# A change to a kernel

A Trainium2 kernel in raw Bass. Each change is traced through the code before it is run; then its result is given, and at the end why.

## The inputs

From the reference program:

~~~python
D_MODEL = 1024
BATCH = 1
SEQ = 512
DEPTH = 1
HEAD_DIM = 64
A_HEADS = 8
A_Q_RANK = 256
A_V_LATENT = 128
IDX_HEADS = 8
IDX_DIM = 64
B_HEADS = 8
D_FF = 2816
MAX_TOPK = 256
Q_BLOCK = 128
ROPE_THETA = 10000.0
EPS = 1e-6
A_WIDTH = A_HEADS * HEAD_DIM
B_WIDTH = B_HEADS * HEAD_DIM
IN_SPLITS = (A_Q_RANK, HEAD_DIM, A_V_LATENT, IDX_DIM, IDX_HEADS,
             B_WIDTH, B_WIDTH, B_WIDTH, D_MODEL, D_MODEL)
IN_COLS = sum(IN_SPLITS)
RET_HEADS = 8
RET_DK = 64
RET_DV = 128
DN_HEADS = 8
DN_DK = 128
DN_DV = 128
CHUNK = 128
SHORT_CONV = 4
FFN_CONV = 3
ROPE_BASE = 10000.0
GN_EPS = 1e-5
RET_QK = RET_HEADS * RET_DK
RET_V = RET_HEADS * RET_DV
DN_QK = DN_HEADS * DN_DK
DN_V = DN_HEADS * DN_DV
SPLITS = (RET_QK, RET_QK, RET_V, RET_V, DN_QK, DN_QK, DN_V, DN_V, DN_HEADS, DN_HEADS, D_MODEL, D_MODEL)
D_IN = sum(SPLITS)
DN_CONV_CH = 2 * DN_QK + DN_V
_drawn_inputs = setup_inputs
def setup_inputs(seed=0):
    out = dict(first_inputs(seed))
    for name, value in second_inputs(seed + 1).items():
        if name != "x":
            out[name + "_2"] = value
    return out
def setup_inputs(seed=0):
    import zlib
    import numpy as np
    out = dict(_drawn_inputs(seed))
    spreads = {}
    factors = {'g_ffn1': 3.939,
     'g_mix': 3.41,
     'g_cq': 6.108,
     'g_q_a': 8.0,
     'g_k_a': 8.0,
     'g_ffn2': 5.961,
     'ret_norm_g_2': 31.368,
     'dn_norm_g_2': 34.552,
     'ffn_conv_b_2': 64.0,
     'g_mix_2': 4.381,
     'g_ffn_2': 8.0}
    for name, (base, spread) in spreads.items():
        noise = np.random.default_rng([zlib.crc32(name.encode()), seed]).standard_normal(out[name].shape)
        drawn = base * np.exp(spread * noise) if base else spread * noise
        out[name] = __import__('jax').numpy.asarray(drawn.astype(out[name].dtype))
    for name, factor in factors.items():
        out[name] = (out[name] * factor).astype(out[name].dtype)
    return out
~~~

## The kernel

This version passes the check below. Parts that the changes do not touch are left out, as marked.

~~~python
import functools
import itertools
import math
import numpy as np
import concourse.bass as bass
from concourse import mybir
F32 = mybir.dt.float32
F32R = mybir.dt.float32r
I32 = mybir.dt.int32
ALU = mybir.AluOpType
ACT = mybir.ActivationFunctionType
AX = mybir.AxisListType
P = 128
T = 512
NT = T // P
D = 1024
KD = D // P
FF = 2816
KF = FF // P
HALF = 256
STEPS = FF // HALF
# ... lines 22 to 27 left out
NAMES = ['x', 'positions', 'g_ffn1', 'w1_gate', 'w1_up', 'w1_down', 'g_mix', 'w_in', 'g_cq', 'w_uq_a', 'w_q_idx',
# ... lines 29 to 32 left out
def two_blocks_kernel(nc, A, out):
# ... lines 34 to 42 left out
    def sem(name):
        return nc.alloc_semaphore(name)
# ... lines 45 to 47 left out
    xT = at("xT", [P, KD, T])
    h_hi = at("h_hi", [P, KD, T], F32R)
    h_lo = at("h_lo", [P, KD, T], F32R)
    work = at("work", [P, 4096])
    vecs = at("vecs", [P, 4, P])
    ident = at("ident", [P, P])
    ones = at("ones", [P, P])
# ... lines 55 to 57 left out
    wi_raw = at("wi_raw", [P, KD, 8])
# ... lines 59 to 61 left out
    rstat = at("rstat", [P, 64])
    eps_c, one_c = stat[:, 52:53], stat[:, 53:54]
    SCOPE = sb_next[0]
    assert SCOPE % LINE == 0
    PS = nc.alloc_psum_tensor("PS", [P, 8, 512], F32)
    G_FFN1, G_MIX, G_FFN2, G_MIX2, G_FFNB, G_RET, G_DN, G_CQ = 0, 8, 16, 24, 32, 40, 48, 49
    N_ROWS0 = 51
    def gain(base, k):
        return vecs[:, 0, base + k:base + k + 1]
    counts = [("up0", 22), ("dn0", 22), ("mid1", 10), ("merge1", 12), ("wout", 8), ("up1", 22), ("dn1", 22),
              ("ret", 12), ("merge2a", 4), ("dn", 24), ("merge2b", 4), ("wo", 8), ("up2", 22), ("dn2", 22)]
    U = {}
# ... lines 74 to 77 left out
    w_in = [sem("w_in0"), sem("w_in1")]
    w_hi = sem("w_hi")
    w_lo = sem("w_lo")
    w_used = sem("w_used")
    e_in, e_hi, e_lo = [sem("e_in0"), sem("e_in1")], sem("e_hi"), sem("e_lo")
# ... lines 83 to 85 left out
    dve_step, act_step, pool_step = sem("dve_step"), sem("act_step"), sem("pool_step")
    count = {"d": 0, "a": 0, "p": 0}
    def dve_link(ins):
        count["d"] += 1
        ins.then_inc(dve_step, 1)
        nc.vector.wait_ge(dve_step, count["d"])
# ... lines 92 to 99 left out
    def load(sp, u, slot, pieces):
        if not isinstance(u, int) or u >= 2:
            sp.wait_ge(w_lo, u - 1)
        for dst, src in pieces:
            sp.dma_start(dst, src).then_inc(w_in[slot], 16)
    def panel(sp, u, w, k0, nk, c0):
        dst = raw[:, u % 2, 0:nk * 512].rearrange("p (k c) -> p k c", k=nk)
        src = w[k0 * P:(k0 + nk) * P, c0:c0 + 512].rearrange("(k p) c -> p k c", p=P)
        h = nk // 2
        load(sp, u, u % 2, [(dst[:, 0:h], src[:, 0:h]), (dst[:, h:nk], src[:, h:nk])])
    def panel_parts(w, s, k0, c0):
        dst = raw[:, s, :].rearrange("p (k c) -> p k c", k=4)
        src = w[k0 * P:(k0 + 4) * P, c0:c0 + 512].rearrange("(k p) c -> p k c", p=P)
        return [(dst[:, k:k + 1], src[:, k:k + 1]) for k in range(4)]
    def up_parts(wg, wu, s):
        dst = raw[:, s, :].rearrange("p (k c) -> p k c", k=4)
        parts = []
        for k in (0, 2):
            for j, (w, c0) in enumerate((wg, wu)):
# ... lines 119 to 129 left out
    def early_pool(pool, stage):
        for s in range(2):
            pool.wait_ge(e_hi, 2 * EARLY.index(stage) + s + 1)
            pool.tensor_tensor(wl[:, s, EH], raw[:, s, EH], wh[:, s, EH].bitcast(F32), ALU.subtract).then_inc(e_lo, 1)
    def await_early(pe, stage):
        pe.wait_ge(e_lo, 2 * EARLY.index(stage) + 2)
    def round_unit(act, u, slot, half_u, size=2048):
        act.wait_ge(w_in[slot], 32 * (half_u + 1))
        if not isinstance(u, int) or u >= 2:
            act.wait_ge(w_used, u - 1)
        nc.scalar.activation(wh[:, slot, 0:size], raw[:, slot, 0:size], ACT.Copy).then_inc(w_hi, 1)
# ... lines 141 to 143 left out
    def lo_unit(pool, u, slot, size=2048):
        pool.wait_ge(w_hi, u + 1)
        for c in range(0, size, 1024):
            part = slice(c, c + 1024)
            ins = nc.gpsimd.tensor_tensor(wl[:, slot, part], raw[:, slot, part], wh[:, slot, part].bitcast(F32), ALU.subtract)
        ins.then_inc(w_lo, 1)
    def los(pool, u, n, size=2048):
        for j in range(u, u + n):
            lo_unit(pool, j, j % 2, size)
    def mm3(dst, sh, sl, mh, ml, start, stop):
# ... lines 154 to 166 stand in the diff
                    asides[4 * k + m]()
        ins.then_inc(w_used, 1)
        return ins
    def unit_N(pe, u, bank, k0, nk, sh, sl, first, last, ready=None, free=None, asides={}):
        pe.wait_ge(w_lo, u + 1)
        W, L = (x[:, u % 2, 0:nk * 512].rearrange("p (k c) -> p k c", k=nk) for x in (wh, wl))
        for k in range(nk):
            if ready:
                pe.wait_ge(ready[0], ready[1] + k0 + k + 1)
            for t in range(NT):
                a, b = sh[:, k0 + k, t * P:(t + 1) * P], sl[:, k0 + k, t * P:(t + 1) * P]
                dst = PS[:, bank + t, :]
                if free and k == 0:
                    pe.wait_ge(free[0], free[1] + t + 1)
                nc.tensor.matmul(dst, a, W[:, k, :], start=first and k == 0, stop=False)
                nc.tensor.matmul(dst, a, L[:, k, :], start=False, stop=False)
                ins = nc.tensor.matmul(dst, b, W[:, k, :], start=False, stop=last and k == nk - 1)
                if 4 * k + t in asides:
                    asides[4 * k + t]()
        ins.then_inc(w_used, 1)
        return ins
    crow = at("crow", [P, 4, P], offset=SCOPE)
    xnat = at("xnat", [P, NT, D], offset=SCOPE + 2048)
    posi = at("posi", [P, 2 * NT], I32, offset=SCOPE + 2048 + 16384)
# ... lines 191 to 195 left out
    consts_in, x_in, consts_set, crow_T, vecs_set, x_T, angles_set = (
        sem(s) for s in ("consts_in", "x_in", "consts_set", "crow_T", "vecs_set", "x_T", "angles_set"))
    x_ready = sem("x_ready")
    wi_set = sem("wi_set")
    N_CONST_DMAS = 12
    late_in, x_in2 = sem("late_in"), sem("x_in2")
    def start_act_queue(act):
        rows = [(0, G_FFN1, 'g_ffn1', KD), (0, G_MIX, 'g_mix', KD), (0, G_FFN2, 'g_ffn2', KD),
                (0, G_MIX2, 'g_mix_2', KD), (0, G_FFNB, 'g_ffn_2', KD), (0, G_RET, 'ret_norm_g_2', KD),
                (0, G_DN, 'dn_norm_g_2', 1), (0, G_CQ, 'g_cq', 2)]
        for tile, row, name, n in rows:
            act.dma_start(crow[row:row + n, tile, :], A[name][0].rearrange("(k p) -> k p", p=P)).then_inc(consts_in, 16)
        act.dma_start(crow[0:96, 1, :], A['dn_conv_w_2'][0].rearrange("w (k p) -> (w k) p", p=P)).then_inc(consts_in, 16)
# ... lines 209 to 221 stand in the diff
        for j in range(32):
            f = float(np.float32(np.float32(10000.0) ** (-np.float32(2 * j) / np.float32(64))))
            pool.memset(invf[:, j:j + 1], f)
        pool.memset(eps_c, EPS)
        pool.memset(one_c, 1.0)
        pool_link(pool.iota(posi[:, NT:2 * NT], pattern=[[P, NT]], base=0, channel_multiplier=1))
        pool.affine_select(out=ident[:, :], in_=ident[:, :], compare_op=ALU.not_equal, fill=1.0, base=0,
                           pattern=[[-1, P]], channel_multiplier=1).then_inc(consts_set, 1)
    def start_pe(pe):
# ... lines 231 to 244 stand in the diff
                pe.wait_ge(vecs_set, 1)
            for t in range(2 if k < KD - 1 else 0, NT):
                ins = turn(k, t)
            ins.then_inc(x_T, 1)
    def start_dve(dve):
        dve.wait_ge(crow_T, 1)
# ... lines 251 to 262 stand in the diff
        dve_link(dve.tensor_copy(posf[:, :], posi[:, :]))
        dve_link(dve.tensor_tensor(ang[:, :, :], posf[:, :].unsqueeze(2).to_broadcast([P, 2 * NT, 32]),
                                   invf[:, :].unsqueeze(1).to_broadcast([P, 2 * NT, 32]), ALU.mult))
        magic = 1.5 * 2 ** 23
        dve_link(dve.tensor_scalar(turn[:, :, :], ang[:, :, :], 1 / TWO_PI, magic, ALU.mult, ALU.add))
        dve_link(dve.tensor_scalar(turn[:, :, :], turn[:, :, :], magic, None, ALU.subtract))
# ... lines 269 to 283 left out
    H_DONE = (0, 8, 24, 32, 48)
    HF_DONE = {1: 0, 3: 8}
    NORM_AT = (80 * 1024, 0, 80 * 1024, 48 * 1024, 80 * 1024, 16 * 1024)
    nscr = [at(f"norm{n}", [P, 4, T], offset=SCOPE + o) for n, o in enumerate(NORM_AT)]
    rcol = stat[:, 48:52]
    sq_ready, sq_used, ss_ready, sd_ready, hf_ready, hi_ready, h_ready, rcol_set = (
        sem(s) for s in ("sq_ready", "sq_used", "ss_ready", "sd_ready", "hf_ready", "hi_ready", "h_ready", "rcol_set"))
    def raw_low(dve, n, k, g):
        dve.wait_ge(hi_ready, H_DONE[n] + k + 1)
        dve.scalar_tensor_tensor(h_lo[:, k, :], xT[:, k, :], gain(g, k), h_hi[:, k, :].bitcast(F32),
                                 ALU.mult, ALU.subtract).then_inc(h_ready, 1)
    def norm_act(act, n, g, u, cols):
        sq, rstd = nscr[n][:, 0:2, :], nscr[n][:, 3, :]
        size = 1024 if n else 2048
        rounds(act, u, 1, size)
        for k in range(KD):
            act.wait_ge(x_ready, KD * n + k + 1)
            act.activation(h_hi[:, k, :], xT[:, k, :], ACT.Copy, scale=gain(g, k)).then_inc(hi_ready, 1)
            if k == 3:
                rounds(act, u + 1, 1, size)
        for k in range(KD):
            if k >= 2:
                act.wait_ge(sq_used, 7 * n + max(k - 2, 1))
            act.activation(sq[:, k % 2, :], xT[:, k, :], ACT.Square).then_inc(sq_ready, 1)
        rounds(act, u + 2, 1)
        act.activation(stat[:, 63:64], eps_c, ACT.Sqrt)
        act.wait_ge(ss_ready, n + 1)
        if cols:
            act.activation(rcol, PS[:, 6, 0:4], ACT.Sqrt, bias=eps_c, scale=1.0 / D)
        act.activation(rstd, PS[:, 7, :], ACT.Sqrt, bias=eps_c, scale=1.0 / D).then_inc(sd_ready, 1)
    def scaled_high(act, n, k, u):
        act.wait_ge(hf_ready, HF_DONE[n] + k + 1)
        act.wait_ge(w_used, u + 3 + k // 4)
        act.activation(h_hi[:, k, :], nscr[n][:, k % 2, :], ACT.Copy).then_inc(hi_ready, 1)
    def norm_pe(pe, n, cols):
        acc = nscr[n][:, 2, :]
        pe.wait_ge(sq_used, 7 * (n + 1))
        if cols:
            for t in range(NT):
                nc.tensor.matmul(PS[:, 6, t:t + 1], acc[:, t * P:(t + 1) * P], ones[:, 0:1], start=True, stop=True)
        nc.tensor.matmul(PS[:, 7, :], ones[:, :], acc, start=True, stop=True).then_inc(ss_ready, 1)
    def norm_dve(dve, n, g, cols):
# ... lines 326 to 332 left out
        if cols:
            dve.reciprocal(rcol, rcol).then_inc(rcol_set, 1)
        dve_link(dve.reciprocal(rstd, rstd))
    def scaled_dve(dve, n, g, a, b):
        sq, rstd = nscr[n][:, 0:2, :], nscr[n][:, 3, :]
        for k in range(a, b + 1):
            if k < b:
                if k >= 2:
                    dve.wait_ge(h_ready, H_DONE[n] + KD + k - 1)
                dve.scalar_tensor_tensor(sq[:, k % 2, :], xT[:, k, :], gain(g, k), rstd, ALU.mult, ALU.mult).then_inc(hf_ready, 1)
            if k > a:
                dve.wait_ge(hi_ready, H_DONE[n] + KD + k)
                dve.tensor_tensor(h_lo[:, k - 1, :], sq[:, (k - 1) % 2, :], h_hi[:, k - 1, :].bitcast(F32),
                                  ALU.subtract).then_inc(h_ready, 1)
# ... lines 347 to 354 left out
    up_ev, sg_ready, conv_done, prod_ready, a_hi, a_ready, dn_done = (
        sem(s) for s in ("up_ev", "sg_ready", "conv_done", "prod_ready", "a_hi", "a_ready", "dn_done"))
    gate_set, up_set = sem("gate_set"), sem("up_set")
    def up_sp(sp, f, wg, wu):
        u0 = U[f"up{f}"]
        def step(i, s):
            dst = raw[:, s, :].rearrange("p (k c) -> p k c", k=4)
            pieces = []
            for j, (w, c0) in enumerate((wg, wu)):
                src = w[s * 512:(s + 1) * 512, bass.ds(i * HALF + c0, HALF)].rearrange("(k p) c -> p k c", p=P)
                pieces.append((dst[:, :, j * HALF:(j + 1) * HALF], src))
            load(sp, u0 + 2 * i + s, s, pieces)
        if f == 0:
# ... lines 368 to 373 stand in the diff
        with sp.Fori(1, STEPS) as i:
            for s in range(2):
                step(i, s)
    def up_pool(pool, f):
        u0 = U[f"up{f}"]
        with pool.Fori(1, STEPS) as i:
            for s in range(2):
# ... lines 381 to 392 stand in the diff
        pe.wait_ge(out, b0 + 1)
        step(2, 0)
        with pe.Fori(1, STEPS // 2) as pair:
            for i, bank in ((2 * pair + 1, 4), (2 * pair + 2, 0)):
                pe.wait_ge(out, b0 + i - 1)
                step(i, bank)
    def up_act(act, f, aside=None):
        u0, b0, n = U[f"up{f}"], STEPS * f, 2 * f
# ... lines 401 to 415 left out
        def between(j, bank):
            round_unit(act, u0 + 2 * j + 3, 1, u0 // 2 + j + 1)
            evac(j, bank)
            round_unit(act, u0 + 2 * j + 4, 0, u0 // 2 + j + 2)
            high_part(j, bank)
        rounds(act, u0 + 3, 1)
        evac(0, 0)
        rounds(act, u0 + 4, 1)
# ... lines 424 to 430 left out
        def last(meanwhile=None):
# ... lines 432 to 435 left out
        return last
    def up_dve(dve, f, aside=None):
        u0, b0, n = U[f"up{f}"], STEPS * f, 2 * f
        rstd = nscr[n][:, 3, :]
        def step(j, bank, par):
            dve.wait_ge(w_used, u0 + 2 * j + 2)
            if f < 2:
                src = prod[:, par, :].rearrange("p (a b) -> p a b", a=2)
                gate = sg[:, par, :].rearrange("p (a b) -> p a b", a=2)
                both = rstd.unsqueeze(1).to_broadcast([P, 2, T])
                dve.tensor_tensor(gate, PS[:, bank:bank + 2, :], both, ALU.mult).then_inc(gate_set, 1)
                dve.tensor_tensor(src, PS[:, bank + 2:bank + 4, :], both, ALU.mult).then_inc(up_set, 1)
                dve.wait_ge(up_set, b0 + j + 1)
                dve.wait_ge(sg_ready, b0 + j + 1)
                dve.tensor_tensor(src, gate, src, ALU.mult).then_inc(up_ev, 1)
            else:
                dve.tensor_tensor(taps_in[:, :, :], PS[:, bank:bank + 4, :], rstd.unsqueeze(1).to_broadcast([P, 4, T]),
                                  ALU.mult).then_inc(up_ev, 1)
                dve.wait_ge(up_ev, b0 + j + 1)
                dve.wait_ge(a_ready, b0 + j)
                taps(dve, j)
                dve.wait_ge(sg_ready, b0 + j + 1)
                src = taps_out[:, 0:2, :]
                dve.tensor_tensor(src, src, taps_out[:, 2:4, :], ALU.mult).then_inc(prod_ready, 1)
            dve.wait_ge(a_hi, b0 + j + 1)
            dve.tensor_tensor(act_lo[:, bass.ds(2 * j, 2), :], src, act_hi[:, bass.ds(2 * j, 2), :].bitcast(F32),
                              ALU.subtract).then_inc(a_ready, 1)
        step(0, 0, 0)
        if aside:
            aside(dve)
        with dve.Fori(0, STEPS // 2) as pair:
            i = 2 * pair + 1
            step(i, 4, 1)
            step(i + 1, 0, 0)
    tap_a, tap_b = sem("tap_a"), sem("tap_b")
# ... lines 471 to 488 left out
    def down_sp(sp, stage, w, steps, following=None):
        u0 = U[stage]
        def step(i):
            for s in range(2):
                pieces = [(raw[:, s, c:c + 512], w[bass.ds((2 * i + s) * P, P), c:c + 512]) for c in (0, 512)]
                load(sp, u0 + 2 * i + s, s, pieces)
        step(0)
        if following:
            sp.wait_ge(w_hi, u0 + 1)
            early_sp(sp, following)
        with sp.Fori(1, steps) as i:
            step(i)
    def down_act(act, stage, steps, before=None):
        u0 = U[stage]
        def rnd(i):
            for s in range(2):
                round_unit(act, u0 + 2 * i + s, s, u0 // 2 + i, 1024)
        if before:
            round_unit(act, u0 + 1, 1, u0 // 2, 1024)
            if stage in NEXT:
                before()
                rnd(1)
            else:
                before(lambda: rnd(1))
# ... lines 513 to 527 left out
    def down_pe(pe, stage, order, steps, mh, ml, ready, banks, free):
        u0 = U[stage]
        def step(i, first=False, last=False):
            if callable(ready):
                ready(i)
            else:
                pe.wait_ge(ready[0], ready[1] + i + 1)
            for s, n in itertools.product(range(2), range(KD)):
                m = banks[n] if first and s == 0 else n
                if n == 0:
                    pe.wait_ge(w_lo, u0 + 2 * i + s + 1)
                if first and s == 0 and n in free:
                    pe.wait_ge(*free[n])
                ins = mm3(PS[:, m, :], wh[:, s, m * P:(m + 1) * P], wl[:, s, m * P:(m + 1) * P],
                          mh[:, bass.ds(2 * i + s, 1), :].rearrange("p a b -> p (a b)"),
                          ml[:, bass.ds(2 * i + s, 1), :].rearrange("p a b -> p (a b)"),
                          first and s == 0, last and s == 1)
                if n == KD - 1:
                    ins.then_inc(w_used, 1)
                elif last and s == 1:
                    ins.then_inc(dn_done, 1)
        step(0, first=True)
        with pe.Fori(1, steps - 1) as i:
            step(i)
        step(steps - 1, last=True)
    def residual(dve, stage, order, steps, scale, m):
# ... lines 554 to 557 left out
        dve.scalar_tensor_tensor(xT[:, m, :], PS[:, m, :], scale, xT[:, m, :], ALU.mult, ALU.add).then_inc(x_ready, 1)
    def down_dve(dve, stage, order, steps, scale, g):
        for m in range(KD + 4):
            if m < KD:
                residual(dve, stage, order, steps, scale, m)
            if m >= 4:
                raw_low(dve, order + 1, m - 4, g)
# ... lines 565 to 576 left out
    lg, pr, pT = stack(R1, ("lg", [P, 2, T], F32), ("pr", [P, 3, T], F32), ("pT", [P, NT, 512], F32))
# ... lines 578 to 588 left out
    stage_b = at("stage_b", [P, 2, T], offset=Y_A + 10240)
    stage_a = at("stage_a", [P, 2, T], offset=R1 + 20480)
# ... lines 591 to 597 left out
    (m1_consts, m1_dma, wi_mm, wi_ev, cqn_set, cq_T, cq_s, kd_set, kd_T, qa_set, qa_T, qi_set, qi_T, m1_sd, m1_act) = (
        sem("m1_" + s) for s in "consts dma wi_mm wi_ev cqn_set cq_T cq_set kd_set kd_T qa_set qa_T qi_set qi_T sd act".split())
    M1_ACT = "pn wiT cq_hi qb0 qb1 qb2 qb3 kT qa_sq lat wv0 wv1 wv2 wv3 kb qi qa vb".split()
    def by_act(name):
        return m1_act, M1_ACT.index(name) + 1
    b_z, b_ln, b_sp, b_spm, b_acc, b_exp, b_am, b_pv, b_hi, b_lo = (
# ... lines 604 to 610 stand in the diff
    k_in, k_hi, k_lo = sem("k_in"), sem("k_hi"), sem("k_lo")
    fl_out = [sem("fl_out0"), sem("fl_out1")]
    u1 = U["mid1"]
    def bcast_h(table, heads):
        return table.unsqueeze(2).to_broadcast([P, NT, heads, 32])
    def rotate(link, src, dst, heads, cs, sn):
# ... lines 617 to 624 left out
        link(v.tensor_tensor(dst[:, :, :, 0:32], a, b, ALU.subtract))
        v.tensor_tensor(a, x1, s, ALU.mult)
        link(v.tensor_tensor(b, x2, c, ALU.mult))
        return v.tensor_tensor(dst[:, :, :, 32:64], a, b, ALU.add)
    um = U["merge1"]
    GATES, JOBS = 2 * KD, 4 * KD
# ... lines 631 to 636 stand in the diff
    def unit_of(j):
        return um + (j // 2 if j < GATES else GATES // 2 + (j - GATES) // 4)
    def ends_unit(j):
# ... lines 640 to 646 stand in the diff
            return w_used, unit_of(j) + 1
        return fl_mm, sum(not ends_unit(i) for i in range(j + 1))
    def ended(step):
        a, b = sum(STEPS1[:step]), sum(STEPS1[:step + 1])
        ends = list(itertools.accumulate(products(j) for j in range(JOBS)))
        return [j for j in range(JOBS) if a < ends[j] <= b]
    def fill(pe, n):
        for _ in range(n):
            at_mm["n"] += 1
            ends = list(itertools.accumulate(products(j) for j in range(JOBS)))
            j = next(j for j in range(JOBS) if ends[j] >= at_mm["n"])
            k = at_mm["n"] - 1 - (ends[j] - products(j))
            u = unit_of(j)
# ... lines 660 to 667 stand in the diff
                    pe.wait_ge(a_lg, 8 * NT)
                if GATES + 3 <= j < GATES + KD:
                    pe.wait_ge(g_mul, j - GATES - 2)
                if j == GATES + KD:
                    pe.wait_ge(a_ylo, 8)
                if j >= GATES + KD + 5:
                    pe.wait_ge(g_mul, j - GATES - 4)
            if j < GATES:
                c, cols, mh, ml = j % 2, HALF, h_hi, h_lo
            else:
                c, cols, (mh, ml) = j % 4, 512, ((yb_hi, yb_lo) if j < GATES + KD else (ya_hi, ya_lo))
            at_k = slice(k * cols + c * P, k * cols + (c + 1) * P)
            ins = mm3(PS[:, bank_of(j), :], wh[:, u % 2, at_k], wl[:, u % 2, at_k], mh[:, k, :], ml[:, k, :],
# ... lines 681 to 683 left out
                    ins.then_inc(w_used, 1)
                else:
                    ins.then_inc(fl_mm, 1)
    def gate_copy(eng, copy, j):
# ... lines 688 to 694 stand in the diff
        for j in ended(step):
            if 10 <= j < GATES:
                gate_copy(act, act_copy, j)
                if ends_unit(j):
                    rounds(act, unit_of(j) + 2, 1)
    def merge1_sp(sp):
        w = A['w_in'][0]
        for v in range(12):
            u = um + v
            if v < GATES // 2:
# ... lines 705 to 708 left out
            else:
                panel(sp, u, A['w_o_b' if v < 10 else 'w_o_a'][0], 0, 4, 512 * (v % 2))
            if 2 <= v < 3 + GATES // 2:
                for j in range(max(2 * v - 5, 0), min(2 * v - 3, GATES)):
                    sp.wait_ge(fl_ev, j + 1)
                    sp.dma_start(gates[j], (stage_b if j < 10 else stage_a)[:, j % 2, :]).then_inc(fl_out[j % 2], 16)
# ... lines 715 to 720 left out
        for par in range(2):
            sp.wait_ge(fl_out[par], 8 * GATES)
# ... lines 723 to 726 left out
    def mid1_sp(sp):
        w = A['w_in'][0]
        for u, c0 in ((u1, 0), (u1 + 2, 520), (u1 + 6, 1032), (u1 + 8, 1544)):
            if u == u1 + 6:
                panel(sp, u1 + 4, A['w_uq_a'][0], 0, 2, 0)
                panel(sp, u1 + 5, A['w_q_idx'][0], 0, 2, 0)
# ... lines 733 to 744 left out
    def mid1_pool(pool):
        pool.wait_ge(x_ready, KD * 2)
# ... lines 747 to 752 left out
        pool.wait_ge(late_in, 32)
        fold_gain(pool, wi_g, fold_i, wi_raw, 8, G_MIX).then_inc(wi_set, 1)
# ... lines 755 to 757 left out
        pool.tensor_tensor(wl[:, 0, EH], raw[:, 0, EH], wh[:, 0, EH].bitcast(F32), ALU.subtract).then_inc(k_lo, 1)
# ... lines 759 to 761 left out
        pool.wait_ge(h_ready, H_DONE[1] + KD + 1)
        pool.tensor_tensor(qbT[:, :, :], qbT[:, :, :], nscr[1][:, 3, :].unsqueeze(1).to_broadcast([P, 4, T]), ALU.mult).then_inc(qb_set, 1)
        los(pool, um, 1)
        for i in range(1, NT):
            pool.wait_ge(a_rused, 8 * i)
# ... lines 767 to 786 left out
    wi_T = sem("wi_turned")
    wi_g, fold_i = stack(Y_B + 8192, ("wi_g", [P, KD, 32], F32), ("fold_i", [P, 32], F32))
    def fold_gain(pool, wg, fold, w, n, g):
        pool.memset(wg[:, :, n:32], 0.0)
        pool_link(pool.tensor_tensor(fold[:, :], ident[:, 0:32], ident[:, 32:64], ALU.add))
        for c in (64, 96):
            pool_link(pool.tensor_tensor(fold[:, :], fold[:, :], ident[:, c:c + 32], ALU.add))
        return pool.tensor_tensor(wg[:, :, 0:n], w[:, :, :], vecs[:, 0, g:g + KD].unsqueeze(2).to_broadcast([P, KD, n]), ALU.mult)
    def narrow_product(wg, bank):
        for k in range(KD):
            j = 32 * (k % 4)
            ins = nc.tensor.matmul(PS[j:j + 32, bank, :], wg[:, k, :], xT[:, k, :], start=k < 4, stop=k >= 4, skip_group_check=True)
# ... lines 799 to 803 left out
    def mid1_pe(pe):
        await_early(pe, "dn0")
        unit_N(pe, u1, 0, 0, 4, h_hi, h_lo, True, False, (h_ready, H_DONE[1]))
        unit_N(pe, u1 + 1, 0, 4, 4, h_hi, h_lo, False, True, (h_ready, H_DONE[1]), asides={7: lambda: norm_pe(pe, 1, True)})
        pe.wait_ge(sd_ready, 2)
        def turn_cq():
            pe.wait_ge(*by_act("pn"))
            pe.wait_ge(cqn_set, 1)
            for k in range(2):
                for t in range(NT):
                    ins = pe.transpose(PS[:, k, t * P:(t + 1) * P], pn[:, t, k * P:(k + 1) * P], ident[:, :])
# ... lines 815 to 838 left out
        unit_T(pe, u1 + 7, 1, 4, 4, 4, h_hi, h_lo, False, True, (h_ready, H_DONE[1] + KD),
               asides={6: lambda: turn_latent(pe), 10: lambda: head_values(pe)})
# ... lines 841 to 855 left out
    def head_values(pe):
        pe.wait_ge(wuv_in, 16)
# ... lines 858 to 879 left out
    def index_act(act):
        n = 0
        act.wait_ge(w_used, u1 + 10)
        for i in range(1, NT):
            for h in range(8):
                act.wait_ge(a_dot, n + 1)
                if n >= 2:
                    act.wait_ge(a_rused, n - 1)
# ... lines 888 to 896 left out
    def index_dve(dve):
        n = 0
        for i in range(1, NT):
            s = score[:, soff[i]:soff[i + 1]]
            for h in range(8):
# ... lines 902 to 905 left out
                else:
                    dve.wait_ge(a_rused, n)
                    ins = dve.scalar_tensor_tensor(s, lgi[:, n % 2, 0:(i + 1) * P], w, s, ALU.mult, ALU.add)
                ins.then_inc(a_rused, 1)
# ... lines 910 to 966 left out
    def stick_act(act):
        rounds(act, um + 1, 1)
        for p in range(4):
            act.wait_ge(b_z, p + 1)
            for h in (2 * p, 2 * p + 1):
# ... lines 972 to 975 left out
                act_link(act.activation(e, e, ACT.Exp, scale=-1.0))
# ... lines 977 to 989 left out
    def stick_dve(dve):
# ... lines 991 to 996 left out
        def low(p):
            dve.wait_ge(b_hi, p + 1)
            dve.tensor_tensor(yb_lo[:, p, :], PS[:, 6, :], yb_hi[:, p, :].bitcast(F32), ALU.subtract).then_inc(b_lo, 1)
# ... lines 1000 to 1010 left out
    LAG, GS = 2, 8 * NT
    def sparse_pe(pe):
        pe.wait_ge(b_exp, 8)
        for g in range(GS + LAG + 3):
            if g < GS:
                if g % 2 == 0:
                    i, S = g // 8, (g // 8 + 1) * P
                    if g:
                        pe.wait_ge(a_lg, g)
                    for h in (g % 8, g % 8 + 1):
                        r = PER * (h % 2)
                        nc.tensor.matmul(PS[:, h % 2, 0:S], qaT[r:r + PER, h // 2, i * P:(i + 1) * P],
                                         kaT[r:r + PER, 0:S], start=True, stop=True).then_inc(a_lgm, 1)
# ... lines 1024 to 1038 left out
            if 0 <= n < GS:
                i, h = n // 8, n % 8
                pe.wait_ge(a_pr, n + 1)
                for j in range(i + 1):
                    ins = pe.transpose(PS[:, 2 + j, (h % 4) * P:(h % 4 + 1) * P], pr[:, n % 3, j * P:(j + 1) * P], ident[:, :])
# ... lines 1044 to 1047 left out
    def sparse_act(act):
        for g in range(GS + LAG + 3):
            if g < GS:
                S = (g // 8 + 1) * P
                act.wait_ge(a_lg, g + 1)
                if g >= 3:
# ... lines 1054 to 1059 stand in the diff
                if n >= 4:
                    act.wait_ge(a_o, n // 4)
                act.activation(pT[:, 0:n // 8 + 1, :], PS[:, 2:3 + n // 8, :], ACT.Copy).then_inc(a_pTev, 1)
            if n >= 5 and n % 4 == 1:
                quad = n // 4 - 1
                act.wait_ge(a_o, quad + 1)
                act.activation(quad_of_y(ya_hi, quad), PS[:, 6, 0:256].rearrange("p (a b) -> p a b", a=2),
                               ACT.Copy).then_inc(a_yhi, 1)
            gate_out(act, 1 + g)
            if g in (GS, GS + 1):
                gate_sigmoid(act, g - GS, sig_b)
# ... lines 1071 to 1083 stand in the diff
                chosen = drop[:, soff[i]:soff[i + 1]] if i else lower[:, :]
                dve.wait_ge(a_lgm, g + 1)
                if g >= 2:
                    dve.wait_ge(a_exp, g - 1)
                dve_link(dve.tensor_tensor_reduce(out=lg[:, g % 2, 0:S], in0=PS[:, g % 2, 0:S], in1=chosen, scale=1.0,
# ... lines 1089 to 1094 stand in the diff
                for m in (1, 2, 3):
                    branch_b(dve, m)
            if n >= 5 and n % 4 == 1:
                quad = n // 4 - 1
                if quad == 0:
# ... lines 1100 to 1102 left out
                dve.tensor_tensor(quad_of_y(ya_lo, quad), PS[:, 6, 0:256].rearrange("p (a b) -> p a b", a=2),
                                  quad_of_y(ya_hi, quad).bitcast(F32), ALU.subtract).then_inc(a_ylo, 1)
    kd = work[:, 2048:3072].rearrange("p (t c) -> p t c", t=NT)
    def mid1_act(act):
        act.wait_ge(x_ready, KD * 2)
        act.dma_start(gq[:, :], A['g_q_a'][0].partition_broadcast(P)).then_inc(m1_dma, 16)
        act.dma_start(gk[:, :], A['g_k_a'][0].partition_broadcast(P)).then_inc(m1_dma, 16)
        act.dma_start(wuv[:, :, :], A['w_uv_a'][0].rearrange("h c d -> c h d")).then_inc(wuv_in, 16)
# ... lines 1111 to 1113 left out
        for t in range(NT):
            ins = act.activation(pn[:, t, :], PS[:, t, :], ACT.Copy, scale=rcol[:, t:t + 1])
# ... lines 1116 to 1122 left out
        for k in range(2):
            ins = act.activation(cq_hi[:, k, :], PS[:, k, :], ACT.Copy, scale=gain(G_CQ, k))
# ... lines 1125 to 1128 left out
        for m in range(4):
            act.activation(qbT[:, m, :], PS[:, 4 + m, :], ACT.Copy, scale=PER ** -0.5).then_inc(m1_act, 1)
# ... lines 1131 to 1160 left out
        act.activation(qaT[:, :, :], PS[:, 4:8, :], ACT.Copy, scale=PER ** -0.5).then_inc(m1_act, 1)
    def mid1_dve(dve):
# ... lines 1163 to 1170 left out
        dve_link(dve.reciprocal(stat[:, 0:8], stat[:, 0:8]))
# ... lines 1172 to 1177 left out
        for j, c0 in enumerate((256, 448)):
# ... lines 1179 to 1187 left out
        for k in range(2):
            ins = dve.scalar_tensor_tensor(cq_lo[:, k, :], PS[:, k, :], gain(G_CQ, k), cq_hi[:, k, :].bitcast(F32),
                                           ALU.mult, ALU.subtract)
# ... lines 1191 to 1203 left out
        dve_link(dve.reciprocal(stat[:, 8:40], stat[:, 8:40]))
# ... lines 1205 to 1215 left out
    def branch_b(dve, m):
        j = GATES + m
        dve.wait_ge(g_sig, m // 4 + 1)
        dve.wait_ge(*job_done(j))
        dve.tensor_tensor(sig_b[:, m, :], sig_b[:, m, :], PS[:, bank_of(j), :], ALU.mult).then_inc(g_mul, 1)
# ... lines 1221 to 1233 left out
    def merge1_dve(dve):
        for m in range(4, KD):
            branch_b(dve, m)
        for m in range(KD + 1):
            if m < KD:
# ... lines 1239 to 1241 left out
                dve.tensor_tensor(sig_a[:, m, :], sig_a[:, m, :], PS[:, bank_of(j), :], ALU.mult).then_inc(g_mul, 1)
                dve.wait_ge(g_mul, KD + m + 1)
                dve.tensor_tensor(sig_a[:, m, :], sig_a[:, m, :], sig_b[:, m, :], ALU.add).then_inc(g_sum, 1)
            if m:
                dve.wait_ge(g_hi, m)
                dve.tensor_tensor(mg_lo[:, m - 1, :], sig_a[:, m - 1, :], mg_hi[:, m - 1, :].bitcast(F32),
                                  ALU.subtract).then_inc(mg_ready, 1)
# ... lines 1249 to 1271 left out
    (r2_dma, rq_set, rq_T, rq_ev, rk_set, rk_T, rk_ev, rv_ev, wb_set, ba_mm, ba_ev, rg_ev, r_sc, r_dec,
     r_sT, r_out, r_var, r_sd, r_on, r_T, r_y, r_hi, r_lo, p_sig, p_sp, p_ln, p_g, p_G, p_Gn, p_eG, p_done, diff_set,
     lv_set) = (
        sem("r_" + s) for s in ("dma rq_set rq_T rq_ev rk_set rk_T rk_ev rv_ev wb ba_mm ba_ev rg_ev sc dec sT out var "
# ... lines 1276 to 1305 left out
    def wide_out(act, q, bank):
# ... lines 1307 to 1310 left out
        act.activation(stage2[s % 2][:, :], PS[:, bank, :], ACT.Copy).then_inc(fl_ev, 1)
    def wide_store(sp, o):
        for s in (2 * o - KD, 2 * o - KD + 1):
            sp.wait_ge(fl_ev, GATES + s + 1)
# ... lines 1315 to 1335 left out
    def ret_pool(pool):
        pool.wait_ge(x_ready, KD * 4)
# ... lines 1338 to 1365 left out
    ba_cp, ba_T = sem("ba_copied"), sem("ba_turned")
    def ret_pe(pe):
# ... lines 1368 to 1394 left out
        for p in range(4):
# ... lines 1396 to 1403 left out
            if p == 0:
                pe.wait_ge(p_g, 1)
                nc.tensor.matmul(PS[:, 2, 0:32], upto[:, :], small[:, 32:64], start=True, stop=True)
                nc.tensor.matmul(PS[:, 2, 32:64], ones[:, :], small[:, 32:64], start=True, stop=True).then_inc(p_G, 1)
# ... lines 1408 to 1440 left out
    def ret_act(act):
        act.wait_ge(x_ready, KD * 4)
        act.dma_start(wb_raw[:, :, :], A['w_in_2'][0, :, 7168:7184].rearrange("(k p) c -> p k c", p=P)).then_inc(r2_dma, 16)
        act.dma_start(alog, A['dn_a_log_2'][0].partition_broadcast(P)).then_inc(r2_dma, 16)
        act.dma_start(dtb, A['dn_dt_bias_2'][0].partition_broadcast(P)).then_inc(r2_dma, 16)
# ... lines 1446 to 1456 left out
        for k in range(4):
            act.wait_ge(rk_T, k + 1)
            act.activation(rkT[:, k, :], PS[:, 4 + k, :], ACT.Copy, scale=PER ** -0.5).then_inc(rk_ev, 1)
# ... lines 1460 to 1469 left out
        act_link(act.activation(kdf, kdf, ACT.Exp, scale=-1.0))
# ... lines 1471 to 1495 left out
    def ret_decay(act, h):
        if h >= 2:
            act.wait_ge(r_sT, h - 1)
        act.activation(dec[:, h % 2, :], diff[:, :], ACT.Exp, scale=loggam[h]).then_inc(r_dec, 1)
# ... lines 1500 to 1591 left out
    def ret_low(dve, h):
        dve.wait_ge(r_hi, h + 1)
        dve.tensor_tensor(yr_lo[:, h, :], rgT[:, h, :], yr_hi[:, h, :].bitcast(F32), ALU.subtract).then_inc(r_lo, 1)
# ... lines 1595 to 1598 left out
    M1_copied, br_ready, gd_in = sem("M1_copied"), sem("br_ready"), sem("gd_in")
# ... lines 1600 to 1628 left out
        for m, bank in ((1, 5), (2, 6), (3, 7), (0, 2)):
# ... lines 1630 to 1655 left out
    def merge2b_load(act):
        for par in range(2):
            act.wait_ge(fl_out[par], 8 * GATES + 8 * GATES)
        for dst, first, done in ((sig_r, 0, g_in), (sig_d, KD, gd_in)):
            for n in range(2):
                act.dma_start(dst[:, 4 * n:4 * n + 4, :],
                              gates2[first + 4 * n:first + 4 * n + 4].rearrange("k p t -> p k t")).then_inc(done, 16)
# ... lines 1663 to 1678 left out
    def merge2b_dve(dve):
# ... lines 1680 to 1684 left out
        for n in range(2):
# ... lines 1686 to 1689 left out
            for m in range(4 * n, 4 * n + 5):
# ... lines 1691 to 1693 left out
                if m > 4 * n:
                    dve.wait_ge(g_hi, KD + m)
                    dve.tensor_tensor(ml2[:, m - 1, :], sig_d[:, m - 1, :], mh2[:, m - 1, :].bitcast(F32),
                                      ALU.subtract).then_inc(br_ready, 1)
# ... lines 1698 to 1711 left out
    v_conv = sem("dn_v_conv")
    attn_set, attn_T, attn_ev = sem("dn_attn_set"), sem("dn_attn_turned"), sem("dn_attn_copied")
    passed = {e: sem("dn_" + e) for e in POINTS}
    d_scaled = sem("dn_scaled")
    d_X, d_Xm, d_TU, d_Um, d_wS, d_vn, d_kv, d_S = (sem("dn_" + x) for x in "X Xm TU Um wS vn kv S".split())
# ... lines 1717 to 1775 left out
    def delta_pe(pe):
        mm = nc.tensor.matmul
        for pp in range(4):
# ... lines 1779 to 1821 left out
            await_point(pe, "dve", pp, "A")
# ... lines 1823 to 1827 left out
            pe.wait_ge(fl_ev, GATES + q - KD + 1)
            wide_mm(pe, q + 2, 2, 0, KD)
            turn_v(pe, pp, 6)
            pe.wait_ge(fl_ev, GATES + q - KD + 2)
# ... lines 1832 to 1912 left out
            await_point(pe, "dve", pp, "on")
# ... lines 1914 to 1936 left out
    def next_panel(pe, pp, n):
        mh, ml = (h_hi, h_lo) if pp < 3 else (do_hi, do_lo)
        for _ in range(n):
# ... lines 1940 to 1947 left out
            if s < 2:
                pe.wait_ge(fl_ev, GATES + 4 * pp + 3 + s)
# ... lines 1950 to 2042 left out
    def delta_dve(dve):
        tt = nc.vector.tensor_tensor
        for pp in range(4):
# ... lines 2046 to 2079 left out
            await_point(dve, "dve", pp, "A")
# ... lines 2081 to 2098 left out
            for l, b in enumerate(LEVELS):
# ... lines 2100 to 2110 left out
                for e in range(2):
                    dve.wait_ge(d_TU, n + e + 1)
                    part = slice(e * 256, (e + 1) * 256)
                    first, second = halves(Tc[:, part], b)[0], halves(Uc[:, part], b)[1]
                    t_bank, u_bank = tu_banks(l, e)
                    tt(first, first, PS[:, t_bank, 0:128].rearrange("p (g r) -> p g r", r=b), ALU.subtract)
                    tt(second, second, PS[:, u_bank, 0:128].rearrange("p (g r) -> p g r", r=b), ALU.subtract).then_inc(d_Um, 1)
# ... lines 2118 to 2127 left out
            for c in range(NT):
                if c:
                    for e in range(2):
                        dve.wait_ge(d_wS, 2 * (3 * pp + c - 1) + e + 1)
                        tt(tile_of(wX, e, c), tile_of(wX, e, c), PS[:, 6 + e, 0:P], ALU.subtract).then_inc(d_vn, 1)
# ... lines 2133 to 2156 left out
    f_mul, f_high, f_out = (sem("f_" + s) for s in "mul high out".split())
# ... lines 2158 to 2161 left out
    def last_down_pe(pe):
        u0 = U["dn2"]
# ... lines 2164 to 2176 left out
        def step(i, ts=range(NT)):
            pe.wait_ge(a_ready, 2 * STEPS + i + 1)
            for s in range(2):
                pe.wait_ge(w_lo, u0 + 2 * i + s + 1)
                for t in ts:
                    for c in range(2):
                        ins = products(i, s, t, c)
                if ts[-1] != 3 or len(ts) == NT:
                    ins.then_inc(w_used, 1)
# ... lines 2186 to 2195 left out
        for s, t in ((0, 0), (0, 1), (0, 2), (1, 0), (0, 3), (1, 1), (1, 2), (1, 3)):
            if t == 0:
                pe.wait_ge(w_lo, u0 + 2 * i + s + 1)
# ... lines 2199 to 2202 left out
    def final_act(act):
# ... lines 2204 to 2213 left out
        act.activation(outn[:, 3, 0:SHARE], PS[:, 6, 0:SHARE], ACT.Copy, scale=rcol[:, 3:4]).then_inc(hf_ready, 1)
# ... lines 2215 to 2218 left out
    def final_dve(dve):
# ... lines 2220 to 2224 left out
        for t in range(NT):
# ... lines 2226 to 2228 left out
            dve.reciprocal(rcol[:, t:t + 1], rcol[:, t:t + 1]).then_inc(rcol_set, 1)
# ... lines 2230 to 2235 left out
    def final_sp(sp):
        o = out[0].rearrange("(t p) d -> p t d", p=P)
        sp.wait_ge(w_used, U["dn2"] + 2 * (STEPS - 2))
        sp.dma_start(grow[:, :], A['g_final_2'].partition_broadcast(P)).then_inc(grow_in, 16)
# ... lines 2240 to 2248 left out
    with nc.Block() as block:
        @block.sync
        def _(sp):
# ... lines 2252 to 2267 left out
        def _(pool):
# ... lines 2269 to 2287 left out
        def _(act):
# ... lines 2289 to 2310 left out
        def _(dve):
# ... lines 2312 to 2335 left out
        def _(pe):
# ... lines 2337 to 2373 left out
~~~

## The check

Each version is built for the chip and then run in the instruction-level simulator with its race detector on. The run must end, and the outputs must be finite and agree with the reference within bounds. A version can fail by a data race, a semaphore race, a deadlock, NaN or inf, wrong values, a read of memory that it has not written, or a refusal by the build. The simulator fills memory that was never written with NaN and refuses most reads of bytes that still belong to an earlier tile.

## Change 1, to the kernel above

~~~diff
--- before.py
+++ after.py
@@ -154,13 +154,15 @@
         nc.tensor.matmul(dst, sh, mh, start=start, stop=False)
         nc.tensor.matmul(dst, sh, ml, start=False, stop=False)
         return nc.tensor.matmul(dst, sl, mh, start=False, stop=stop)
-    def unit_T(pe, u, slot, bank, k0, nk, mh, ml, first, last, ready=None, asides={}):
+    def unit_T(pe, u, slot, bank, k0, nk, mh, ml, first, last, ready=None, asides={}, free=None):
         pe.wait_ge(w_lo, u + 1)
         W, L = (x[:, slot, 0:nk * 512].rearrange("p (k c) -> p k c", k=nk) for x in (wh, wl))
         for k in range(nk):
             if ready:
                 pe.wait_ge(ready[0], ready[1] + k0 + k + 1)
             for m in range(4):
+                if free and k == 0:
+                    pe.wait_ge(free, m + 1)
                 ins = mm3(PS[:, bank + m, :], W[:, k, m * P:(m + 1) * P], L[:, k, m * P:(m + 1) * P],
                           mh[:, k0 + k, :], ml[:, k0 + k, :], first and k == 0, last and k == nk - 1)
                 if 4 * k + m in asides:
@@ -209,13 +211,14 @@
         act.dma_start(crow[0:88, 2, :], A['ffn_conv_w_2'][0, 0:2].rearrange("w (k p) -> (w k) p", p=P)).then_inc(consts_in, 16)
         act.dma_start(crow[0:44, 3, :], A['ffn_conv_w_2'][0, 2:3].rearrange("w (k p) -> (w k) p", p=P)).then_inc(consts_in, 16)
         act.dma_start(crow[44:88, 3, :], A['ffn_conv_b_2'][0].rearrange("(k p) -> k p", p=P)).then_inc(consts_in, 16)
-        act.dma_start(wi_raw[:, :, :], A['w_in'][0, :, 512:520].rearrange("(k p) c -> p k c", p=P)).then_inc(late_in, 16)
-        with nc.allow_non_contiguous_dma("512 positions, token on partition"):
-            act.dma_start(posi[:, 0:NT], A['positions'][0].rearrange("(t p) -> p t", p=P)).then_inc(late_in, 16)
     def start_sp(sp):
         xs = A['x'][0].rearrange("(t p) d -> p t d", p=P)
         for t in range(NT):
             sp.dma_start(xnat[:, t, :], xs[:, t, :]).then_inc(x_in if t < 2 else x_in2, 16)
+    def late_sp(sp):
+        sp.dma_start(wi_raw[:, :, :], A['w_in'][0, :, 512:520].rearrange("(k p) c -> p k c", p=P)).then_inc(late_in, 16)
+        with nc.allow_non_contiguous_dma("512 positions, token on partition"):
+            sp.dma_start(posi[:, 0:NT], A['positions'][0].rearrange("(t p) -> p t", p=P)).then_inc(late_in, 16)
     def start_pool(pool):
         pool.memset(ident[:, :], 0.0)
         pool.memset(ones[:, :], 1.0)
@@ -231,14 +234,16 @@
         def turn(k, t):
             return pe.transpose(PS[:, k, t * P:(t + 1) * P], xnat[:, t, k * P:(k + 1) * P], ident[:, :])
         pe.wait_ge(consts_set, 1)
+        for _ in range(14):
+            nc.tensor.matmul(PS[:, 6, 0:P], ones[:, :], ones[:, :], start=True, stop=True)
+        pe.wait_ge(consts_in, 16 * N_CONST_DMAS)
+        for tile, n in enumerate((N_ROWS0, 96, 88, 88)):
+            ins = pe.transpose(PS[:, 7, tile * P:tile * P + n], crow[0:n, tile, :], ident[0:n, 0:n])
+        ins.then_inc(crow_T, 1)
         pe.wait_ge(x_in, 32)
         for t in range(2):
             for k in range(KD - 1):
                 turn(k, t)
-        pe.wait_ge(consts_in, 16 * N_CONST_DMAS)
-        for tile, n in enumerate((N_ROWS0, 96, 88, 88)):
-            ins = pe.transpose(PS[:, 7, tile * P:tile * P + n], crow[0:n, tile, :], ident[0:n, 0:n])
-        ins.then_inc(crow_T, 1)
         pe.wait_ge(x_in2, 32)
         for k in range(KD):
             if k == KD - 1:
@@ -251,12 +256,19 @@
         for tile, n in enumerate((N_ROWS0, 96, 88, 88)):
             ins = dve.tensor_copy(vecs[:, tile, 0:n], PS[:, 7, tile * P:tile * P + n])
         ins.then_inc(vecs_set, 1)
-        for k in range(KD + 3):
+        def turned(k):
+            dve.wait_ge(x_T, k + 1)
+            dve.tensor_copy(xT[:, k, :], PS[:, k, :]).then_inc(x_ready, 1)
+        turned(0)
+        turned(1)
+        dve.wait_ge(hi_ready, 1)
+        dve.scalar_tensor_tensor(h_lo[:, 0, :], PS[:, 0, :], gain(G_FFN1, 0), h_hi[:, 0, :].bitcast(F32),
+                                 ALU.mult, ALU.subtract).then_inc(h_ready, 1)
+        for k in range(2, KD + 2):
             if k < KD:
-                dve.wait_ge(x_T, k + 1)
-                dve.tensor_copy(xT[:, k, :], PS[:, k, :]).then_inc(x_ready, 1)
+                turned(k)
             if k >= 3:
-                raw_low(dve, 0, k - 3, G_FFN1)
+                raw_low(dve, 0, k - 2, G_FFN1)
     def angles_dve(dve):
         dve.wait_ge(late_in, 32)
         dve.wait_ge(consts_set, 1)
@@ -368,6 +380,7 @@
             step(0, 0)
             start_sp(sp)
             step(0, 1)
+            late_sp(sp)
         else:
             for s in range(2):
                 load(sp, u0 + s, s, up_parts(wg, wu, s)[0:2])
@@ -381,12 +394,12 @@
                 lo_unit(pool, u0 + 2 * i + s, s)
     def up_pe(pe, f):
         u0, b0, n = U[f"up{f}"], STEPS * f, 2 * f
-        def step(i, bank, fresh=None, asides={}):
-            unit_T(pe, u0 + 2 * i, 0, bank, 0, 4, h_hi, h_lo, True, False, fresh)
+        def step(i, bank, fresh=None, asides={}, free=None):
+            unit_T(pe, u0 + 2 * i, 0, bank, 0, 4, h_hi, h_lo, True, False, fresh, free=free)
             unit_T(pe, u0 + 2 * i + 1, 1, bank, 4, 4, h_hi, h_lo, False, True, fresh, asides)
         if f:
             await_early(pe, ("wout", "wo")[f - 1])
-        step(0, 0, (h_ready, H_DONE[n]), {7: lambda: norm_pe(pe, n, False)})
+        step(0, 0, (h_ready, H_DONE[n]), {7: lambda: norm_pe(pe, n, False)}, free=None if f else x_ready)
         pe.wait_ge(sd_ready, n + 1)
         step(1, 4)
         out = up_set if f < 2 else up_ev
@@ -604,7 +617,7 @@
         sem("b_" + s) for s in "z ln sp spm acc exp am pv hi lo".split())
     a_dot, a_relu, a_causal, a_lg, a_lgm, a_exp, a_pr, a_pT, a_pTev, lat_T, wv_mm, a_o, a_yhi, a_ylo = (
         sem("a_" + s) for s in "dot relu causal lg lgm exp pr pT pTev latT wv o yhi ylo".split())
-    a_rused, wuv_in = sem("a_rused"), sem("wuv_in")
+    a_rused, wuv_in, a_rec = sem("a_rused"), sem("wuv_in"), sem("a_rec")
     g_sig, g_mul, g_sum, g_hi, mg_ready, g_in = (sem("g_" + s) for s in "sig mul sum hi ready in".split())
     fl_mm, fl_ev = sem("fl_mm"), sem("fl_ev")
     qb_set = sem("qb_scaled")
@@ -631,6 +644,7 @@
     AHEAD, STICK, LATE = 4, (4, 6, 2, 4), 4
     SPARSE = 4 * [2, 1, 2, 1, 2] + 4 * [1, 1, 2] + [4, 4, 8, 4, 12]
     STEPS1 = [8 + AHEAD + 4 * sum(STICK) + LATE] + SPARSE
+    SPARE = (10, 12)
     at_mm = {"n": 0}
     def products(j):
         return 8 if j < GATES else 4
@@ -640,7 +654,7 @@
         return j + 1 == JOBS or unit_of(j + 1) != unit_of(j)
     def bank_of(j):
         if j < GATES:
-            return 7
+            return 5 if j in SPARE else 7
         return (7, 0, 1)[(j - GATES) % 3] if j < GATES + KD else 2 + (j - GATES - KD) % 5
     def job_done(j):
         if ends_unit(j):
@@ -660,8 +674,9 @@
             if k == 0:
                 if j == 0 or ends_unit(j - 1):
                     pe.wait_ge(w_lo, u + 1)
-                if 1 <= j <= GATES:
-                    pe.wait_ge(fl_ev, j)
+                before = [i for i in range(min(j, GATES)) if bank_of(i) == bank_of(j)]
+                if j <= GATES and before:
+                    pe.wait_ge(fl_ev, before[-1] + 1)
                 if j == GATES:
                     pe.wait_ge(b_lo, 4)
                 if j == GATES + 1:
@@ -688,7 +703,7 @@
         eng.wait_ge(*job_done(j))
         if j >= 2:
             eng.wait_ge(fl_out[j % 2], 16 * (j // 2))
-        copy((stage_b if j < 10 else stage_a)[:, j % 2, :], PS[:, 7, :]).then_inc(fl_ev, 1)
+        copy((stage_b if j < 10 else stage_a)[:, j % 2, :], PS[:, bank_of(j), :]).then_inc(fl_ev, 1)
     def act_copy(dst, src):
         return nc.scalar.activation(dst, src, ACT.Copy)
     def gate_out(act, step):
@@ -1054,6 +1069,11 @@
                     act.wait_ge(a_pT, g - 2)
                 act.activation(pr[:, g % 3, 0:S], lg[:, g % 2, 0:S], ACT.Exp, bias=rstat[:, 32 + g % 2:33 + g % 2],
                                accum_out=rstat[:, 48 + g % 3:49 + g % 3]).then_inc(a_exp, 1)
+            if 1 <= g <= GS:
+                m = g - 1
+                S = (m // 8 + 1) * P
+                act.wait_ge(a_rec, g)
+                act.activation(pr[:, m % 3, 0:S], pr[:, m % 3, 0:S], ACT.Copy, scale=rstat[:, 38 + m % 2:39 + m % 2]).then_inc(a_pr, 1)
             n = g - LAG
             if 0 <= n < GS and n % 4 == 3:
                 act.wait_ge(a_pT, n + 1)
@@ -1071,13 +1091,6 @@
     def sparse_dve(dve):
         for g in range(GS + LAG + 3):
             n = g - LAG
-            if 0 <= n < GS:
-                S = (n // 8 + 1) * P
-                dve.wait_ge(a_exp, n + 1)
-                if n:
-                    dve.wait_ge(a_pr, n)
-                dve_link(dve.reciprocal(rstat[:, 38:39], rstat[:, 48 + n % 3:49 + n % 3]))
-                dve.tensor_scalar(pr[:, n % 3, 0:S], pr[:, n % 3, 0:S], rstat[:, 38:39], None, ALU.mult).then_inc(a_pr, 1)
             if g < GS:
                 i = g // 8
                 S = (i + 1) * P
@@ -1089,6 +1102,12 @@
                                                   scalar=TAKEN, op0=ALU.add, op1=ALU.max, accum_out=rstat[:, 52 + g % 2:53 + g % 2]))
                 dve.tensor_scalar(rstat[:, 32 + g % 2:33 + g % 2], rstat[:, 52 + g % 2:53 + g % 2], -1.0, None,
                                   ALU.mult).then_inc(a_lg, 1)
+            if 1 <= g <= GS:
+                dve.wait_ge(a_exp, g)
+                if g >= 3:
+                    dve.wait_ge(a_pr, g - 2)
+                m = g - 1
+                dve.reciprocal(rstat[:, 38 + m % 2:39 + m % 2], rstat[:, 48 + m % 3:49 + m % 3]).then_inc(a_rec, 1)
             if n == GS:
                 branch_b(dve, 0)
             if n == GS + 1:
~~~

### Trace

1. Hunks in order.
- `unit_T` gains `free`; at k == 0 PE waits `free >= m+1` before writing bank+m.
- The `wi_raw` and `posi` loads (`late_in`) move from the ACT queue to `late_sp`.
- `start_pe`: 14 warm-up matmuls into `PS[:, 6, 0:P]`; the crow transposes (bank 7, `crow_T`) move ahead of the x transposes.
- `start_dve`: `turned(0)`, `turned(1)`, a new `h_lo[:, 0, :]` write that reads `PS[:, 0, :]`, and `raw_low` with index k-2.
- `up_sp`: `late_sp(sp)` after `step(0, 1)`.
- `up_pe`: `free=x_ready` for f == 0, first unit only.
- New semaphore `a_rec`; `SPARE = (10, 12)`; `bank_of` gives 5 for those jobs.
- `fill`: the `fl_ev` wait follows the last job on the same bank; `gate_copy` reads `bank_of(j)`.
- The softmax scale moves from DVE to ACT using `rstat[:, 38 + m % 2]`; the DVE reciprocal increments `a_rec`.

2. `late_sp`. There are still two DMAs of 16, and the readers wait `late_in >= 32`. SP reaches it after `load` for u = 0 and 1, which do not wait because u < 2. The `posi` write is not moved past its reader, since that waits on `late_in`.

3. Warm-up matmuls. They read `ones`, which is set by `pool.memset(ones...)`; `consts_set` is incremented on the later `affine_select`, after `pool_link` on the iota. They write bank 6 columns 0:128, and `turn(6, 0)` later overwrites those columns. The Trainium skill, "TensorE: Matmul & The Clock Gate", states that matmuls start and end in program order, so the two PE writes are ordered. The output is 128 columns in one bank, which is legal.

4. Crow transposes. They wait `consts_in >= 192` and write bank 7. DVE waits `crow_T >= 1` and copies bank 7 while PE writes banks 0 to 6. `turn(7, t)` still waits `vecs_set >= 1`. No bank is shared during the copy.

5. Counts in `start_dve`. `x_ready` goes 1, 2 from the first two calls, then k = 2..7 bring it to 8. The `h_ready` increments are k = 0 (new line), then loop k = 3..9 gives `raw_low` indices 1..7, for a total of 8, which equals `H_DONE[1]`. `raw_low(1)` at k = 3 waits `hi_ready >= 2`; ACT gives that after `x_ready >= 2`. ACT's `rounds(act, u + 1, ...)` at k == 3 has u+1 < 2 and no `w_used` wait. No cycle forms.

6. Does the new read of `PS[:, 0, :]` collide with PE? Writes to bank 0 end before `x_T >= 1`, waited in `turned(0)`. The next PE write is `unit_T` at k = 0, m = 0, after `h_ready >= 1`, which this very instruction increments. Its scalar `gain(G_FFN1, 0)` comes from DVE's own `vecs` copy; `hi_ready >= 1` follows `x_ready >= 1`, a later DVE instruction, and ACT already reads the same gain on that chain. One PSUM tensor input, with `h_hi` in SBUF, is legal.

7. Banks 1 to 3 in the first unit. Formerly `h_ready >= 1` came after `turned(3)`; now it comes after `turned(1)`. The `free` waits `x_ready >= 2, 3, 4` for m = 1, 2, 3 order PE's writes after the copies. Bank 7 is written by `norm_pe` after `sq_used >= 7`, which needs the squares of all 8 chunks, hence `x_ready = 8`. Banks 4 to 7 in `step(1, 4)` follow `sd_ready >= 1`.

8. Does `raw_low(k)` read `xT[:, k]` after its copy completes? It waits `hi_ready >= k+1`, which ACT increments after `x_ready >= k+1`. The chain holds for k = 1..7.

9. Gate banks and `fl_ev`, with GATES = 16. j = 10: bank 5, `before` empty, no wait. j = 11: bank 7, last is 9, waits 10. j = 12: bank 5, waits 11. j = 13: waits 12. j = 14: 14. j = 16: bank 7, waits 16. Each value covers the copy of the previous job on that bank, provided `fl_ev` increments come in job order.

10. Placement of jobs 10 and 12. STEPS1[0] = 8 + 4 + 64 + 4 = 80 products, which are jobs 0 to 9. SPARSE then runs 2,1,2,1,2 four times: job 10 is products 81 to 88 at g = 0..4, job 11 at g = 5..9, job 12 at g = 10..14. Its copy is issued by `gate_out(act, 15)` at g = 14. The sparse transposes write banks 2+j with j <= i, so bank 5 is first written at n = 24, g = 26. Is the copy ordered before that? That transpose waits `a_pr >= 25`, now incremented by an ACT instruction issued at ACT's g = 25, behind the job-12 copy. PE also waits `fl_ev >= 14` at job 14 (g = 20), which covers the copy of job 12 directly. ACT reads `PS[:, 2:3 + n // 8]`, reaching bank 5 only at n = 27.

11. Does job 10 overwrite bank 5 while the stick phase still reads it? `sparse_pe` begins with `b_exp >= 8`. Stick lines that name banks are left out, so no stick reader of bank 5 is shown.

12. Can `fl_ev` be met by different increments? Copies 10 to 15 run on ACT. Job 10 no longer waits `fl_ev >= 10`, so that link from copy 9 to copy 10 is gone. In `gate_copy`, copy 10 waits `fl_out[0] >= 80`; SP stores jobs 7 and 8 at v = 6, which orders copy 8, not copy 9. The engine and position of copy 9 are in lines left out. If DVE issues it in `stick_dve`, before `sparse_dve`, then `a_lg` orders it: ACT waits `a_lg >= 5` at g = 4 before copy 10, and DVE increments `a_lg` later in its stream. The printed lines show no unordered pair.

13. Softmax chain, g = 1: DVE waits `a_exp >= 1`, writes `rstat[:, 38]`, `a_rec` = 1. ACT waits `a_rec >= 1` and scales `pr[:, 0]`; the exp that wrote it completed before `a_exp`. At g = 3 DVE rewrites column 38 after `a_pr >= 1`, which is the scale that read it. At g = 32, m = 31: column 39, `a_pr >= 30`; totals of `a_rec` and `a_pr` are 32.

14. Overwrites. Exp g writes `pr[:, g % 3]` and `rstat[:, 48 + g % 3]` after `a_pT >= g-2`; that transpose of n = g-3 waited `a_pr >= g-2`, which follows both the scale and the reciprocal of g-3. Column 39 is new here; the printed users take 32:34, 48:51 and 52:54, and others are left out.

15. Deadlock test. ACT at g waits `a_lg >= g+1` (DVE at g, needing `a_exp >= g-1`), then `a_rec >= g` (DVE at g, needing `a_exp >= g` and `a_pr >= g-2`), both from earlier ACT trips. `a_pT >= g-2` comes from PE at trip g-1, needing `a_pr >= g-2` from ACT trip g-2. PE's `fl_ev` waits are only relaxed. All waits point backwards. The removed DVE block took the `a_exp` and `a_pr` waits with it, and step 13 restores them.

16. Weighing. No fault is established by the printed lines. The riskiest new access is job 10 writing bank 5 with no `fl_ev` wait, bounded before by `pe.wait_ge(b_exp, 8)` and after by `fl_ev >= 11` at job 12; the order of copies 9 and 10 on `fl_ev` is second. The forecast is a pass.

Verdict before the run: it passes the check (chance of passing: 66 in 100).

### Result

The version passed the check.

## Why change 1 passed

A near version failed with a data race:

~~~text
PsumBankConflict: PSUM bank conflict (core 0): Activation READ(PS) and the earlier DVE READ(PS) both use PSUM bank 0, partitions 0-31, and nothing orders them: the earlier instruction is DVE instruction #5 and engine Activation is only synchronized with DVE instructions through #4.
Prior Instruction I-3190 : DVE TensorCopy wait:S[x_T]>=1 out=[dt.float32@xT_52_set:[[4096, 128], [1, 512]]] in=[dt.float32@PS_set:[[4096, 128], [1, 512]]]  update:S[x_ready]++1
[cut]
~~~

From that version to this one:

~~~diff
--- before.py
+++ after.py
@@ -261,8 +261,9 @@
             dve.tensor_copy(xT[:, k, :], PS[:, k, :]).then_inc(x_ready, 1)
         turned(0)
+        turned(1)
         dve.wait_ge(hi_ready, 1)
         dve.scalar_tensor_tensor(h_lo[:, 0, :], PS[:, 0, :], gain(G_FFN1, 0), h_hi[:, 0, :].bitcast(F32),
                                  ALU.mult, ALU.subtract).then_inc(h_ready, 1)
-        for k in range(1, KD + 2):
+        for k in range(2, KD + 2):
             if k < KD:
                 turned(k)
@@ -309,11 +310,6 @@
         rounds(act, u, 1, size)
         for k in range(KD):
-            if n == 0 and k == 0:
-                act.wait_ge(vecs_set, 1)
-                act.wait_ge(x_T, 1)
-                act.activation(h_hi[:, 0, :], PS[:, 0, :], ACT.Copy, scale=gain(g, 0)).then_inc(hi_ready, 1)
-            else:
-                act.wait_ge(x_ready, KD * n + k + 1)
-                act.activation(h_hi[:, k, :], xT[:, k, :], ACT.Copy, scale=gain(g, k)).then_inc(hi_ready, 1)
+            act.wait_ge(x_ready, KD * n + k + 1)
+            act.activation(h_hi[:, k, :], xT[:, k, :], ACT.Copy, scale=gain(g, k)).then_inc(hi_ready, 1)
             if k == 3:
                 rounds(act, u + 1, 1, size)
~~~

The tightest place is PSUM bank 0 at start-up, where the change adds a second reader. The Trainium skill, "PSUM — Partial Sum Buffer", states the deciding rule: two different engines on one bank and quadrant at once raise a collision error, a read against a read included.

In this version only DVE reads bank 0 at start-up, through the copy in `turned(0)` and the new `h_lo[:, 0, :]` instruction. ACT keeps `act.wait_ge(x_ready, KD * n + k + 1)` and reads `xT[:, k, :]` from SBUF. PE's next write to bank 0 waits `h_ready >= 1`, which the last DVE reader increments. Banks 1 to 3 are guarded by `pe.wait_ge(free, m + 1)`, that is `x_ready >= 2, 3, 4`.

The near version had ACT read `PS[:, 0, :]` after `vecs_set >= 1` and `x_T >= 1`. DVE's copy I-3190 waits on the same `x_T >= 1`, so both were released together. `vecs_set` is incremented on the fourth `vecs` copy, which matches "only synchronized with DVE instructions through #4"; `turned(0)` is #5. Message and page agree on bank 0.

Moving `turned(1)` ahead is likely an ordering for speed; `free` would also cover bank 1 without it (not run).

On a chip. No chip run of this version is shown, and a pass in the simulator leaves that open.

The trace in hindsight. Steps 6 and 7 decided it: `h_ready >= 1` and the `free` waits guard banks 0 to 3. Step 6 tested the new read against PE alone and did not ask whether ACT reads bank 0; at start-up it does not.

Step 10 quotes SPARSE as "2,1,2,1,2 four times" and "job 12 at g = 10..14", and the recount agrees (8 products per five steps). 

Steps 5 (`rounds`), 7 (`sq_used`), 10 (`fill` per g), 11, 12 and 14 rested on left-out lines, step 12 on a guess about copy 9. The run settles those doubts for the simulator: no race on bank 5, `fl_ev` or column 39.

To carry over. When a change adds or moves a read of a PSUM bank, list every engine that touches that bank, readers included, and find the completion semaphore between each pair. Two readers released by the same producer semaphore are not ordered against each other.
